# A change to a kernel

A Trainium2 kernel in Tile. Each change is traced through the code before it is run; then its result is given, and at the end why.

## The inputs

From the reference program:

~~~python
D_MODEL = 2048
BATCH = 1
SEQ = 512
DEPTH = 1
MIX_WIDTH = D_MODEL
HG_DK = 128
HG_DV = 128
HG_HEADS = (MIX_WIDTH // 2) // HG_DV
HG_K = HG_HEADS * HG_DK
HG_V = HG_HEADS * HG_DV
GDN_DK = 128
GDN_DV = 128
GDN_HEADS = (MIX_WIDTH - HG_V) // GDN_DV
GDN_K = GDN_HEADS * GDN_DK
GDN_V = GDN_HEADS * GDN_DV
CONV_W = 4
CHUNK = 64
D_FF = 4 * D_MODEL
N_DIR = 2
EPS = 1e-6
IN_SPLITS = (HG_K, HG_K, HG_K, HG_V, HG_V,
             GDN_K, GDN_K, GDN_V, GDN_V,
             N_DIR * GDN_HEADS, N_DIR * GDN_HEADS)
IN_COLS = sum(IN_SPLITS)
kernel_name = "hymba_style_hgrn2_gated_deltanet_encoder_layer"
_first_inputs = setup_inputs
_narrow_inputs = setup_inputs
~~~

The reference program's inputs, by name, type and shape:

~~~text
x: float32 [1, 512, 2048]
norm1_w: float32 [1, 2048]
w_in: float32 [1, 2048, 9248]
hg_lb_logits_fwd: float32 [2, 1024]
hg_lb_logits_bwd: float32 [2, 1024]
hg_norm_w: float32 [1, 128]
gdn_conv_w: float32 [1, 4, 3072]
gdn_a_log: float32 [1, 2, 8]
gdn_dt_bias: float32 [1, 2, 8]
gdn_norm_w: float32 [1, 128]
w_out: float32 [1, 2048, 2048]
norm2_w: float32 [1, 2048]
w_mlp_in: float32 [1, 2048, 8192]
w_mlp_out: float32 [1, 8192, 2048]
final_norm_w: float32 [2048]
~~~

## The kernel

This version passes the check below.

~~~python
from contextlib import ExitStack
import concourse.bass as bass
from concourse import mybir
from concourse._compat import with_exitstack
from concourse.masks import make_identity
F32 = mybir.dt.float32
F32R = mybir.dt.float32r
I32 = mybir.dt.int32
AF = mybir.ActivationFunctionType
ALU = mybir.AluOpType
AX = mybir.AxisListType
PSUM = bass.MemoryType.PSUM
DRAM = bass.MemoryType.DRAM
P = 128
T = 512
NT = T // P
D = 2048
KT = D // P
FF = 4 * D
HD = 128
NH = 8
EPS = 1e-6
BIG = 1e30
DK_SCALE = HD ** -0.5
HQ, HFF, HFB, HI, HG, GQ, GK, GV, GZ, GB = (i * 1024 for i in range(10))
@with_exitstack
def encoder_layer_kernel(ctx, tc, x, norm1_w, w_in, lb_fwd, lb_bwd, hg_norm_w, conv_w,
                         a_log, dt_bias, gdn_norm_w, w_out, norm2_w, w_mlp_in, w_mlp_out,
                         final_norm_w, out, dbg=None):
    nc = tc.nc
    act, dve, pool, pe, sp = nc.scalar, nc.vector, nc.gpsimd, nc.tensor, nc.sync
    x = x[0]
    w_in, w_out, w_mlp_in, w_mlp_out = w_in[0], w_out[0], w_mlp_in[0], w_mlp_out[0]
    out = out[0]
    def show(name, ap):
        if dbg and name in dbg:
            sp.dma_start(dbg[name], ap)
    def after(later, first):
        tc.add_manual_dep(getattr(later, "ins", later), getattr(first, "ins", first).name,
                          mybir.DependencyInfo(mybir.DependencyClass.NoSync, mybir.DependencyReason.DATA),
                          reason="issue order")
    const = ctx.enter_context(tc.tile_pool(name="const", bufs=1))
    big = ctx.enter_context(tc.tile_pool(name="big", bufs=1))
    wp = ctx.enter_context(tc.tile_pool(name="wp", bufs=1))
    small = ctx.enter_context(tc.tile_pool(name="small", bufs=2))
    psp = ctx.enter_context(tc.tile_pool(name="psp", bufs=2, space=PSUM))
    psm = ctx.enter_context(tc.tile_pool(name="psm", bufs=6, space=PSUM))
    dram = ctx.enter_context(tc.tile_pool(name="dram", bufs=1, space=DRAM))
    RAW_BUFS, HL_BUFS = 3, 3
    SUB_RATE = 800.0
    def bank(name):
        return psm.tile([P, 512], F32, tag="mx", name=name)
    def pbank(name):
        return psp.tile([P, 512], F32, tag="pj", name=name)
    def split(raw, name):
        wh = wp.tile([P, 1024], F32R, tag="wh", name="wh_" + name, bufs=HL_BUFS)
        wl = wp.tile([P, 1024], F32R, tag="wl", name="wl_" + name, bufs=HL_BUFS)
        act.activation(wh, raw, AF.Copy)
        dve.tensor_tensor(wl, raw, wh.bitcast(F32), ALU.subtract)
        return wh, wl
    def load_cols(w, k0, c0, name):
        with tc.high_priority():
            raw = wp.tile([P, 1024], F32, tag="raw", name="raw_" + name, bufs=RAW_BUFS)
            ld = sp.dma_start(raw.rearrange("p (k c) -> p k c", c=P),
                              w[k0 * P:(k0 + 8) * P, c0:c0 + P].rearrange("(k p) c -> p k c", p=P))
            if name.startswith("gk0"):
                after(ld, x_last)
            wh, wl = split(raw, name)
        return wh.rearrange("p (k c) -> p k c", c=P), wl.rearrange("p (k c) -> p k c", c=P)
    def load_rows(w, k0, c0, name):
        with tc.high_priority():
            raw = wp.tile([P, 1024], F32, tag="raw", name="raw_" + name, bufs=RAW_BUFS)
            sp.dma_start(raw.rearrange("p (k c) -> p k c", c=512),
                         w[k0 * P:(k0 + 2) * P, c0:c0 + 512].rearrange("(k p) c -> p k c", p=P))
            wh, wl = split(raw, name)
        return wh.rearrange("p (k c) -> p k c", c=512), wl.rearrange("p (k c) -> p k c", c=512)
    def mm3(ps, ah, al, bh, bl, start, stop):
        pe.matmul(ps, ah, bh, start=start, stop=False)
        pe.matmul(ps, ah, bl, start=False, stop=False)
        return pe.matmul(ps, al, bh, start=False, stop=stop)
    def project(w, c0, rh, rl, name, width=P, between=None):
        ps = pbank("pj_" + name)
        for half in range(2):
            if width == P:
                wh, wl = load_cols(w, half * 8, c0, f"{name}_{half}")
            else:
                with tc.high_priority():
                    raw = wp.tile([P, 1024], F32, tag="raw", name=f"raw_{name}_{half}", bufs=RAW_BUFS)
                    rv = raw.rearrange("p (k c) -> p k c", c=P)
                    pool.memset(rv, 0.0)
                    ld = sp.dma_start(rv[:, :, 0:width], w[half * 1024:(half + 1) * 1024,
                                                           c0:c0 + width].rearrange("(k p) c -> p k c", p=P))
                    after(ld, x_last)
                    wh, wl = split(raw, f"{name}_{half}")
                wh = wh.rearrange("p (k c) -> p k c", c=P)
                wl = wl.rearrange("p (k c) -> p k c", c=P)
            for quarter in range(2):
                for j in range(quarter * 4, quarter * 4 + 4):
                    k = half * 8 + j
                    if between is not None:
                        between(k)
                    mm3(ps, wh[:, j], wl[:, j], rh[:, k], rl[:, k], k == 0, k == KT - 1)
                yield ps
    x_in = [big.tile([P, 2, D], F32, tag=tg, name="x_" + tg) for tg in ("B00", "B10")]
    xs = [x_in[t // 2][:, t % 2] for t in range(NT)]
    with tc.high_priority():
        for t in range(NT):
            for i in range(2):
                x_last = sp.dma_start(xs[t][:, i * 1024:(i + 1) * 1024],
                                      x[t * P:(t + 1) * P, i * 1024:(i + 1) * 1024])
    ident = const.tile([P, P], F32, name="ident")
    make_identity(nc, ident)
    eps_c = const.tile([P, 1], F32, name="eps_c")
    dve.memset(eps_c, EPS)
    mhalf = const.tile([P, 1], F32, name="mhalf")
    dve.memset(mhalf, -0.5)
    phalf = const.tile([P, 1], F32, name="phalf")
    dve.memset(phalf, 0.5)
    vec = const.tile([P, 66], F32, name="vec")
    N1, N2, LBF, LBB, HGN, GDN = 0, 16, 32, 48, 64, 65
    ph1 = ExitStack()
    c1 = ph1.enter_context(tc.tile_pool(name="c1", bufs=1))
    wk = ph1.enter_context(tc.tile_pool(name="wk", bufs=1))
    WK_BUFS = 20
    def work(name):
        return wk.tile([P, 512], F32, tag="w", name=name, bufs=WK_BUFS)
    def v4(ap):
        return ap.rearrange("p (n t) -> p n t", t=P)
    convc = c1.tile([P, 96], F32, name="convc")
    lbc = c1.tile([P, 4, 8], F32, name="lbc")
    def small_vectors():
        rows = work("vrows")
        act.dma_start(rows[0:16, 0:P], norm1_w[0].rearrange("(k p) -> k p", p=P))
        act.dma_start(rows[16:32, 0:P], norm2_w[0].rearrange("(k p) -> k p", p=P))
        act.dma_start(rows[32:48, 0:P], lb_fwd.rearrange("r (k p) -> (r k) p", p=P))
        act.dma_start(rows[48:64, 0:P], lb_bwd.rearrange("r (k p) -> (r k) p", p=P))
        act.dma_start(rows[64:65, 0:P], hg_norm_w)
        act.dma_start(rows[65:66, 0:P], gdn_norm_w)
        act.dma_start(rows[0:96, P:2 * P], conv_w[0].rearrange("w (k p) -> (w k) p", p=P))
        pv = bank("pvec")
        pe.transpose(out=pv[:, 0:66], in_=rows[0:66, 0:P], identity=ident[0:66, 0:66])
        pe.transpose(out=pv[:, 128:224], in_=rows[0:96, P:2 * P], identity=ident[0:96, 0:96])
        dve.tensor_copy(vec, pv[:, 0:66])
        dve.tensor_copy(convc, pv[:, 128:224])
    def lower_bounds():
        mx = small.tile([P, 8], F32, name="lbmx")
        e0 = small.tile([P, 8], F32, name="lbe0")
        e1 = small.tile([P, 8], F32, name="lbe1")
        for d, base in ((0, LBF), (1, LBB)):
            l0, l1 = vec[:, base:base + 8], vec[:, base + 8:base + 16]
            dve.tensor_tensor(mx, l0, l1, ALU.max)
            dve.tensor_tensor(e0, l0, mx, ALU.subtract)
            dve.tensor_tensor(e1, l1, mx, ALU.subtract)
            act.activation(e0, e0, AF.Exp)
            act.activation(e1, e1, AF.Exp)
            dve.tensor_tensor(e1, e0, e1, ALU.add)
            dve.reciprocal(e1, e1)
            dve.tensor_tensor(lbc[:, 2 * d], e0, e1, ALU.mult)
            dve.tensor_scalar(lbc[:, 2 * d + 1], lbc[:, 2 * d], -1.0, 1.0, ALU.mult, ALU.add)
    hh = big.tile([P, KT, T], F32R, tag="A0", name="hh")
    hl = big.tile([P, KT, T], F32R, tag="A1", name="hl")
    def rms_scale(ss, n, width, name, post=None):
        r = small.tile([P, n], F32, name="rs_" + name, tag=f"rs{n}", bufs=4)
        dve.tensor_scalar(r, ss, 1.0 / width, EPS, ALU.mult, ALU.add)
        return r, pool.tensor_tensor(r, r, mhalf.to_broadcast([P, n]), ALU.pow)
    def row_norms():
        for t in range(NT):
            ss = small.tile([P, 4], F32, name=f"ss1_{t}", tag="ss1")
            for q in range(4):
                junk = work(f"sq_{t}_{q}")
                xq = xs[t][:, q * 512:(q + 1) * 512]
                if q % 2 == 0:
                    act.activation(junk, xq, AF.Square, accum_out=ss[:, q:q + 1])
                else:
                    dve.scalar_tensor_tensor(junk, xq, 1.0, xq, ALU.mult, ALU.mult, accum_out=ss[:, q:q + 1])
            s1 = small.tile([P, 1], F32, name=f"s1_{t}", tag="s1")
            dve.tensor_reduce(s1, ss, AX.X, ALU.add)
            r, last_pow = rms_scale(s1, 1, D, f"n1_{t}")
            dve.tensor_scalar(xs[t], xs[t], r, None, ALU.mult)
        return last_pow
    def h_transposes(ks):
        bs = [bank(f"tr1_{k}") for k in ks]
        for t in range(NT):
            for k, ps in zip(ks, bs):
                pe.transpose(out=ps[:, t * P:(t + 1) * P], in_=xs[t][:, k * P:(k + 1) * P], identity=ident)
        for k, ps in zip(ks, bs):
            act.activation(hh[:, k], ps, AF.Copy, scale=vec[:, N1 + k:N1 + k + 1])
            dve.scalar_tensor_tensor(hl[:, k], ps, vec[:, N1 + k:N1 + k + 1], hh[:, k].bitcast(F32),
                                     ALU.mult, ALU.subtract)
    ctx.enter_context(tc.manual_schedule(engines={mybir.EngineType.PE}))
    with tc.high_priority():
        small_vectors()
        x_pow = row_norms()
    tris = v4(work("tris"))
    up, lo, zero = tris[:, 0], tris[:, 1], tris[:, 2]
    upi = c1.tile([P, P], I32, name="upi")
    loi = c1.tile([P, P], I32, name="loi")
    neg_up = c1.tile([P, P], F32, name="neg_up")
    neg_lo = c1.tile([P, P], F32, name="neg_lo")
    pos_lo = c1.tile([P, P], F32, name="pos_lo")
    rst = c1.tile([P, T], F32, name="rst")
    def tri(dst, src, fill, lower, strict=False):
        s = -1 if lower else 1
        pool.affine_select(dst, src, pattern=[[s, P]], compare_op=ALU.is_gt if strict else ALU.is_ge,
                           fill=fill, base=0, channel_multiplier=-s)
    one = c1.tile([P, P], F32, name="one")
    def masks():
        pool.memset(one, 1.0)
        pool.memset(zero, 0.0)
        tri(up, one, 0.0, False)
        tri(lo, one, 0.0, True)
        dve.tensor_copy(upi, up)
        dve.tensor_copy(loi, lo)
        tri(neg_up, zero, -BIG, False)
        tri(neg_lo, zero, -BIG, True)
        tri(pos_lo, zero, BIG, True)
        pool.memset(rst, 1.0)
        pool.memset(rst[:, 0:T:32], 0.0)
    masks()
    CF64, CF128, WBF, SFX, CB64, CB128, WAB, PFX, TOTF, TOTB = range(10)
    beta = c1.tile([P, NT, 16], F32, name="beta")
    cum = c1.tile([P, 10, NT, 8], F32, name="cum")
    gdec = c1.tile([P, 6, NT, 8], F32, name="gdec")
    EGF, EGB, KSF, KSB, DLF, DLB = range(6)
    gc_rows = dram.tile([16, T], F32, name="gc_rows")
    def decays():
        yield "ba"
        pba = banks_of.pop("ba")
        ba = work("ba")
        act.activation(ba[0:32, :], pba[0:32, :], AF.Copy)
        yield 1
        pn = bank("pban")
        for n in range(NT):
            pe.transpose(out=pn[:, n * 32:(n + 1) * 32], in_=ba[0:32, n * P:(n + 1) * P],
                         identity=ident[0:32, 0:32])
        nat = pn[:, 0:128].rearrange("p (n c) -> p n c", c=32)
        act.activation(beta, nat[:, :, 0:16], AF.Sigmoid)
        dtb = small.tile([P, 16], F32, name="dtb")
        nal = small.tile([P, 16], F32, name="nal")
        sp.dma_start(dtb, dt_bias.rearrange("o d h -> o (d h)").to_broadcast([P, 16]))
        sp.dma_start(nal, a_log.rearrange("o d h -> o (d h)").to_broadcast([P, 16]))
        ebase = small.tile([P, 1], F32, name="ebase")
        dve.memset(ebase, 2.718281828459045)
        after(pool.tensor_tensor(nal, ebase.to_broadcast([P, 16]), nal, ALU.pow), x_pow)
        tw = work("sp")
        t5 = tw[:, 0:5 * 64].rearrange("p (i n c) -> p i n c", i=5, c=16)
        xa, e, s, s2, acc = (t5[:, i] for i in range(5))
        b16 = dtb.unsqueeze(1).to_broadcast([P, NT, 16])
        dve.tensor_tensor(xa, nat[:, :, 16:32], b16, ALU.add)
        dve.tensor_scalar(e, xa, -1.0, None, ALU.mult)
        dve.tensor_tensor(e, e, xa, ALU.min)
        act.activation(e, e, AF.Exp)
        dve.tensor_scalar(s, e, 2.0, None, ALU.add)
        dve.reciprocal(s, s)
        dve.tensor_tensor(s, e, s, ALU.mult)
        dve.tensor_tensor(s2, s, s, ALU.mult)
        dve.tensor_scalar(acc, s2, 1.0 / 17, None, ALU.mult)
        for c in (15, 13, 11, 9, 7, 5, 3):
            dve.scalar_tensor_tensor(acc, acc, 1.0 / c, s2, ALU.add, ALU.mult)
        dve.scalar_tensor_tensor(acc, acc, 1.0, s, ALU.add, ALU.mult)
        dve.tensor_scalar(xa, xa, 0.0, None, ALU.max)
        dve.scalar_tensor_tensor(acc, acc, 2.0, xa, ALU.mult, ALU.add)
        dve.tensor_scalar(nal, nal, -1.0, None, ALU.mult)
        g = c1.tile([P, NT, 16], F32, name="g")
        dve.tensor_tensor(g, acc, nal.unsqueeze(1).to_broadcast([P, NT, 16]), ALU.mult)
        show("beta", beta.rearrange("p n c -> p (n c)"))
        show("g", g.rearrange("p n c -> p (n c)"))
        yield 4
        cw = [work("cm0"), work("cm1")]
        cm = [v4(cw[0])[:, i] for i in range(4)] + [v4(cw[1])[:, i] for i in range(4)]
        upb, lob, wbf, wab, ups, los = cm[:6]
        pool.tensor_copy(upb, up)
        pool.memset(upb[0:64, 64:128], 0.0)
        pool.tensor_copy(lob, lo)
        pool.memset(lob[64:128, 0:64], 0.0)
        tri(los, one, 0.0, True, strict=True)
        tri(ups, one, 0.0, False, strict=True)
        pool.tensor_copy(wbf, upb)
        pool.tensor_scalar(wbf[0:64, 0:64], los[0:64, 0:64], -1.0, None, ALU.mult)
        pool.tensor_copy(wab, lob)
        pool.tensor_scalar(wab[64:128, 64:128], ups[64:128, 64:128], -1.0, None, ALU.mult)
        pc = bank("pcum")
        for i, (m, d) in enumerate(((upb, 0), (up, 0), (wbf, 0), (los, 0), (lob, 1), (lo, 1), (wab, 1),
                                    (ups, 1), (one, 0), (one, 1))):
            pe.matmul(pc[:, i * 32:(i + 1) * 32], m, g[:, :, d * 8:(d + 1) * 8], start=True, stop=True)
        dve.tensor_copy(cum, pc[:, 0:320].rearrange("p (i n h) -> p i n h", i=10, h=8))
        for i, j in ((EGF, CF128), (EGB, CB128), (KSF, SFX), (KSB, PFX), (DLF, TOTF), (DLB, TOTB)):
            act.activation(gdec[:, i], cum[:, j], AF.Exp)
        for d, m in ((0, upb), (1, lob)):
            pr = bank(f"prow{d}")
            for n in range(NT):
                pe.matmul(pr[0:8, n * P:(n + 1) * P], g[:, n, d * 8:(d + 1) * 8], m, start=True, stop=True)
            rw = work(f"rowsb{d}")
            act.activation(rw[0:8, :], pr[0:8, :], AF.Copy)
            sp.dma_start(gc_rows[d * 8:(d + 1) * 8, :], rw[0:8, :])
        show("cum", cum.rearrange("p i n h -> p (i n h)"))
        yield 0
    def conv_silu(ps, ch, name):
        y = work("cv_" + name)
        w = [convc[:, 24 * j + ch:24 * j + ch + 1] for j in range(4)]
        act.activation(y, ps, AF.Copy, scale=w[2])
        dve.scalar_tensor_tensor(y[:, 2:T], ps[:, 0:T - 2], w[0], y[:, 2:T], ALU.mult, ALU.add)
        dve.scalar_tensor_tensor(y[:, 1:T], ps[:, 0:T - 1], w[1], y[:, 1:T], ALU.mult, ALU.add)
        dve.scalar_tensor_tensor(y[:, 0:T - 1], ps[:, 1:T], w[3], y[:, 0:T - 1], ALU.mult, ALU.add)
        act.activation(y, y, AF.Silu)
        return y
    k_sp = dram.tile([NH, P, T], F32, name="k_sp")
    m_sp = dram.tile([P, 64, 64], F32, name="m_sp")
    c_sp = dram.tile([2, NH, NT, 64, 64], F32, name="c_sp")
    x_sp = dram.tile([P, 64, 64], F32, name="x_sp")
    xt_sp = dram.tile([P, 64, 64], F32, name="xt_sp")
    ccol = c1.tile([P, 2, NT, 8], F32, name="ccol")
    ssk = c1.tile([P, NT, 8], F32, name="ssk")
    def bcast_rows(d, h, name):
        gb = work(name)
        sp.dma_start(gb, gc_rows[d * 8 + h:d * 8 + h + 1, :].to_broadcast([P, T]))
        return gb
    def decay_matrix(gb, wa, wb, mask, sign, h):
        for n in range(NT):
            for half, w in ((0, wa), (1, wb)):
                c = n * P + half * 64
                dve.scalar_tensor_tensor(gb[:, c:c + 64], gb[:, c:c + 64], cum[:, w, n, h:h + 1],
                                         mask[:, half * 64:half * 64 + 64], ALU.subtract, ALU.add)
        act.activation(gb, gb, AF.Exp, scale=sign)
    def delta_first(h):
        yield f"gk{h}"
        k = conv_silu(banks_of.pop(f"gk{h}"), NH + h, f"k{h}")
        sp.dma_start(k_sp[h], k)
        yield 2
        yield ("decays",)
        gbs = [bcast_rows(d, h, f"gb1_{d}_{h}") for d in range(2)]
        decay_matrix(gbs[0], CF128, CF64, pos_lo, -1.0, h)
        decay_matrix(gbs[1], WAB, CB64, neg_lo, 1.0, h)
        yield 2
        G = bank(f"G{h}")
        for n in range(NT):
            c = slice(n * P, (n + 1) * P)
            pe.matmul(G[:, c], k[:, c], k[:, c], start=True, stop=True)
        junk = work(f"junk{h}")
        for n in range(NT):
            c = slice(n * P, (n + 1) * P)
            dve.scalar_tensor_tensor(junk[:, c], G[:, c], 1.0, ident, ALU.mult, ALU.mult,
                                     accum_out=ssk[:, n, h:h + 1])
        rk2 = small.tile([P, NT], F32, name=f"rk2_{h}", tag="rk2")
        dve.tensor_scalar(rk2, ssk[:, :, h], EPS, None, ALU.add)
        dve.reciprocal(rk2, rk2)
        nck = small.tile([P, 2, NT], F32, name=f"nck_{h}", tag="nck")
        for d in range(2):
            dve.tensor_tensor(ccol[:, d, :, h], beta[:, :, d * 8 + h], rk2, ALU.mult)
            dve.tensor_scalar(nck[:, d], ccol[:, d, :, h], -1.0, None, ALU.mult)
        for d in range(2):
            gb = gbs[d]
            for n in range(NT):
                c = slice(n * P, (n + 1) * P)
                dve.scalar_tensor_tensor(gb[:, c], G[:, c], nck[:, d, n:n + 1], gb[:, c], ALU.mult, ALU.mult)
            p0 = d * 64 + h * 8
            g4 = v4(gb)
            for a in range(2):
                r = slice(a * 64, a * 64 + 64)
                sp.dma_start(m_sp[p0 + a:p0 + 8:2].rearrange("n r c -> r n c"), g4[r, :, r])
            sp.dma_start(c_sp[d, h].rearrange("n r c -> r n c"), g4[64:128, :, 0:64])
        yield 0
    def substitution():
        Y = big.tile([P, 64, 64], F32, tag="B10", name="Y")
        prod = wk.tile([P, 1024], F32, name="prod")
        with tc.high_priority():
            sp.dma_start(Y[0:64], m_sp[0:64])
            sp.dma_start(Y[64:128], m_sp[64:128])
        for j in range(1, 63):
            n = 63 - j
            pv = prod[:, 0:n * j].rearrange("p (i c) -> p i c", c=j)
            dve.tensor_tensor(pv, Y[:, j:j + 1, 0:j].to_broadcast([P, n, j]),
                              Y[:, j + 1:64, j:j + 1].to_broadcast([P, n, j]), ALU.mult)
            dve.tensor_tensor(Y[:, j + 1:64, 0:j], Y[:, j + 1:64, 0:j], pv, ALU.add)
            yield 2 * (n * j + 70)
        pool.memset(Y.rearrange("p r c -> p (r c)")[:, 0:4096:65], 1.0)
        sp.dma_start(x_sp, Y)
        for q in range(8):
            xt = work(f"xt{q}")
            xv = xt.rearrange("p (c r) -> p c r", r=64)
            act.activation(xv, Y[:, :, q * 8:(q + 1) * 8].rearrange("p r c -> p c r"), AF.Copy)
            sp.dma_start(xt_sp[:, q * 8:(q + 1) * 8, :], xv)
        yield 0
    mixh = big.tile([P, NH, T], F32, tag="B00", name="mixh")
    def head_norm(o, qcol, wcol, dst, name):
        o4 = v4(o)
        ss = small.tile([P, NT], F32, name="oss_" + name, tag="oss")
        on = work("on_" + name)
        for n in range(NT):
            act.activation(v4(on)[:, n], o4[:, n], AF.Square, accum_out=ss[:, n:n + 1])
        r = small.tile([P, NT], F32, name="orr_" + name, tag="orr")
        if qcol is None:
            dve.tensor_scalar(r, ss, DK_SCALE * DK_SCALE / HD, EPS, ALU.mult, ALU.add)
            pool.tensor_tensor(r, r, mhalf.to_broadcast([P, NT]), ALU.pow)
            dve.tensor_scalar(r, r, DK_SCALE, None, ALU.mult)
        else:
            dve.tensor_tensor(r, qcol, qcol, ALU.mult)
            dve.tensor_tensor(r, r, ss, ALU.mult)
            dve.tensor_scalar(r, r, 1.0 / HD, EPS, ALU.mult, ALU.add)
            pool.tensor_tensor(r, r, mhalf.to_broadcast([P, NT]), ALU.pow)
            dve.tensor_tensor(r, r, qcol, ALU.mult)
        dve.tensor_tensor(v4(on), o4, r.unsqueeze(2).to_broadcast([P, NT, P]), ALU.mult)
        yield 3
        act.activation(dst, transpose4(on, "on_" + name), AF.Copy, scale=wcol)
    def transpose4(src, name):
        pt = bank("tr_" + name)
        for n in range(NT):
            pe.transpose(out=pt[:, n * P:(n + 1) * P], in_=src[:, n * P:(n + 1) * P], identity=ident)
        return pt
    amf = c1.tile([P, NT, P], F32, name="amf")
    amb = c1.tile([P, NT, P], F32, name="amb")
    pool.memset(amf, 0.0)
    pool.memset(amb, 0.0)
    def b32(ap):
        return ap.rearrange("p (b j) -> p b j", j=32)
    def pairs(ap, j):
        return ap.rearrange("p (m two j) -> p m two j", two=2, j=j)
    class Direction:
        pass
    def hgrn_gates(h, d, pf, q):
        lbv, oml = lbc[:, 2 * d, h:h + 1], lbc[:, 2 * d + 1, h:h + 1]
        s1, s2 = work(f"s1_{d}_{h}"), work(f"s2_{d}_{h}")
        act.activation(s1, pf, AF.Sigmoid)
        act.activation(s2, pf, AF.Sigmoid, scale=-1.0)
        act.activation(s1, s1, AF.Ln, scale=oml, bias=lbv)
        c, cr, cl = work(f"c_{d}_{h}"), work(f"cr_{d}_{h}"), work(f"cl_{d}_{h}")
        if d == 0:
            dve.tensor_tensor_scan(c, rst, s1, 0.0, ALU.mult, ALU.add)
        else:
            dve.tensor_tensor_scan(c[:, ::-1], rst, s1[:, ::-1], 0.0, ALU.mult, ALU.add)
        ref = 15 if d == 0 else 16
        last = 31 if d == 0 else 0
        c32 = b32(c)
        dve.tensor_tensor(b32(cr), c32, c32[:, :, ref:ref + 1].to_broadcast([P, 16, 32]), ALU.subtract)
        dve.tensor_tensor(b32(cl), c32, c32[:, :, last:last + 1].to_broadcast([P, 16, 32]), ALU.subtract)
        r = Direction()
        r.d = d
        r.first, r.second = (0, 1) if d == 0 else (1, 0)
        r.dl32 = small.tile([P, 16], F32, name=f"dl32_{d}_{h}", tag="dl32", bufs=4)
        act.activation(s1, cr, AF.Exp)
        act.activation(cr, cr, AF.Exp, scale=-1.0)
        act.activation(cl, cl, AF.Exp, scale=-1.0)
        act.activation(r.dl32, c32[:, :, last], AF.Exp)
        act.activation(c, c, AF.Exp)
        dve.tensor_tensor(s1, q, s1, ALU.mult)
        dve.scalar_tensor_tensor(cr, s2, oml, cr, ALU.mult, ALU.mult)
        dve.tensor_tensor(c, q, c, ALU.mult)
        dve.scalar_tensor_tensor(cl, s2, oml, cl, ALU.mult, ALU.mult)
        r.qp, r.kp, r.qi, r.ks = s1, cr, c, cl
        return r
    def hgrn_extend(h, r, size, dl, name):
        n = T // (2 * size)
        dl2 = dl.rearrange("p (m two) -> p m two", two=2)
        qv, kv = pairs(r.qi, size), pairs(r.ks, size)
        dve.tensor_tensor(qv[:, :, r.second], qv[:, :, r.second],
                          dl2[:, :, r.first:r.first + 1].to_broadcast([P, n, size]), ALU.mult)
        dve.tensor_tensor(kv[:, :, r.first], kv[:, :, r.first],
                          dl2[:, :, r.second:r.second + 1].to_broadcast([P, n, size]), ALU.mult)
        out_dl = small.tile([P, n], F32, name=f"{name}_{r.d}_{h}", tag=name, bufs=4)
        dve.tensor_tensor(out_dl, dl2[:, :, 0], dl2[:, :, 1], ALU.mult)
        return out_dl
    def hgrn_scores_32(h, r):
        r.A = bank(f"A_{r.d}_{h}")
        for n in range(NT):
            b = n * P
            pe.matmul(r.A[:, b:b + P], r.kp[:, b:b + P], r.qp[:, b:b + P], start=True, stop=True)
            for a in range(2):
                s0, t0 = 64 * a + 32 * r.first, 64 * a + 32 * r.second
                pe.matmul(r.A[s0:s0 + 32, b + t0:b + t0 + 32], r.ks[:, b + s0:b + s0 + 32],
                          r.qi[:, b + t0:b + t0 + 32], start=True, stop=True)
        r.dl64 = hgrn_extend(h, r, 32, r.dl32, "dl64")
    def hgrn_scores_64(h, r):
        s0, t0 = 64 * r.first, 64 * r.second
        for n in range(NT):
            b = n * P
            pe.matmul(r.A[s0:s0 + 64, b + t0:b + t0 + 64], r.ks[:, b + s0:b + s0 + 64],
                      r.qi[:, b + t0:b + t0 + 64], start=True, stop=True)
        dve.copy_predicated((amf, amb)[r.d], (upi, loi)[r.d].unsqueeze(1).to_broadcast([P, NT, P]), v4(r.A))
        r.dl128 = hgrn_extend(h, r, 64, r.dl64, "dl128")
    def hgrn_states(h, r, v):
        KV = bank(f"KV_{r.d}_{h}")
        order = (0, 1, 2) if r.d == 0 else (3, 2, 1)
        for n in order:
            c = slice(n * P, (n + 1) * P)
            pe.matmul(KV[:, c], r.kn[:, c], v[:, c], start=True, stop=True)
        r.S = work(f"S_{r.d}_{h}")
        prev = None
        for n in order:
            c = slice(n * P, (n + 1) * P)
            if prev is None:
                act.activation(r.S[:, c], KV[:, c], AF.Copy)
            else:
                dve.scalar_tensor_tensor(r.S[:, c], r.S[:, prev], r.dl128[:, n:n + 1], KV[:, c], ALU.mult, ALU.add)
            prev = c
    def hgrn_keys(h, r):
        kps = transpose4(r.ks, f"ks_{r.d}_{h}")
        r.kn = work(f"kn_{r.d}_{h}")
        act.activation(r.kn, kps, AF.Copy)
    def hgrn_head(h):
        yield f"hq{h}"
        pq = banks_of.pop(f"hq{h}")
        q = work(f"hq{h}")
        act.activation(q, pq, AF.Sigmoid)
        dve.tensor_tensor(q, q, pq, ALU.mult)
        yield f"hff{h}"
        f = hgrn_gates(h, 0, banks_of.pop(f"hff{h}"), q)
        yield f"hfb{h}"
        b = hgrn_gates(h, 1, banks_of.pop(f"hfb{h}"), q)
        yield 1
        hgrn_scores_32(h, f)
        yield 1
        hgrn_scores_64(h, f)
        yield f"hi{h}"
        vT = work(f"vT{h}")
        act.activation(vT, banks_of.pop(f"hi{h}"), AF.Copy)
        hgrn_keys(h, f)
        hgrn_scores_32(h, b)
        yield 1
        v = work(f"vn{h}")
        act.activation(v, transpose4(vT, f"v{h}"), AF.Copy)
        hgrn_scores_64(h, b)
        yield 1
        hgrn_states(h, f, v)
        yield 1
        hgrn_keys(h, b)
        at = work(f"at{h}")
        dve.tensor_tensor(v4(at), amf, amb, ALU.add)
        yield 1
        hgrn_states(h, b, v)
        yield 1
        o = bank(f"o{h}")
        for n in range(NT):
            c = slice(n * P, (n + 1) * P)
            pe.matmul(o[:, c], at[:, c], v[:, c], start=(n == 0), stop=False, skip_group_check=True)
            if n > 0:
                pe.matmul(o[:, c], f.qi[:, c], f.S[:, (n - 1) * P:n * P], start=False, stop=(n == 3),
                          skip_group_check=True)
        yield 1
        for n in range(NT - 1):
            c = slice(n * P, (n + 1) * P)
            pe.matmul(o[:, c], b.qi[:, c], b.S[:, (n + 1) * P:(n + 2) * P], start=False, stop=True,
                      skip_group_check=True)
        yield from head_norm(o, None, vec[:, HGN:HGN + 1], mixh[:, h], f"hg{h}")
        yield 0
    def delta_second(h):
        k = work(f"kr{h}")
        sp.dma_start(k, k_sp[h])
        tf = wk.tile([P, NT, P], F32, name=f"tf{h}", tag="tf", bufs=2)
        tb = wk.tile([P, NT, P], F32, name=f"tb{h}", tag="tb", bufs=2)
        pool.memset(tf[64:128, :, 0:64], 0.0)
        pool.memset(tb[0:64, :, 64:128], 0.0)
        ex = wk.tile([P, NT, 64], F32, name=f"ex{h}", tag="ex", bufs=1)
        cc = wk.tile([P, 2, NT, 64], F32, name=f"cc{h}", tag="cc", bufs=1)
        pf0, pb0 = h * 8, 64 + h * 8
        blk = lambda d_, p_: d_[p_:p_ + 8 - (p_ % 8):2].rearrange("n r c -> r n c")
        sp.dma_start(tf[0:64, :, 0:64], blk(xt_sp, pf0))
        sp.dma_start(tf[64:128, :, 64:128], blk(xt_sp, pf0 + 1))
        sp.dma_start(tb[0:64, :, 0:64], blk(x_sp, pb0))
        sp.dma_start(tb[64:128, :, 64:128], blk(x_sp, pb0 + 1))
        sp.dma_start(ex[0:64], blk(x_sp, pf0))
        sp.dma_start(ex[64:128], blk(xt_sp, pb0 + 1))
        for d in range(2):
            sp.dma_start(cc[64:128, d], c_sp[d, h].rearrange("n r c -> r n c"))
        df, db = bcast_rows(0, h, f"gb2_0_{h}"), bcast_rows(1, h, f"gb2_1_{h}")
        yield f"gq{h}"
        q = conv_silu(banks_of.pop(f"gq{h}"), h, f"q{h}")
        b, a = slice(64, 128), slice(0, 64)
        ym = bank(f"ym{h}")
        for n in range(NT):
            pe.matmul(ym[a, n * 64:n * 64 + 64], cc[b, 0, n], tf[b, n, b], start=True, stop=True)
            pe.matmul(ym[a, 256 + n * 64:256 + n * 64 + 64], cc[b, 1, n], ex[b, n], start=True, stop=True)
        ys = work(f"ys{h}")
        act.activation(ys[a, :], ym[a, :], AF.Copy)
        decay_matrix(df, CF64, WBF, neg_up, 1.0, h)
        decay_matrix(db, WAB, CB64, neg_lo, 1.0, h)
        yield 2
        kps = transpose4(k, f"gk{h}")
        ksf, ksb = work(f"ksf{h}"), work(f"ksb{h}")
        col4 = lambda ap: ap.unsqueeze(2).to_broadcast([P, NT, P])
        dve.tensor_tensor(v4(ksf), v4(kps), col4(gdec[:, KSF, :, h]), ALU.mult)
        dve.tensor_tensor(v4(ksb), v4(kps), col4(gdec[:, KSB, :, h]), ALU.mult)
        cols = small.tile([P, 6, NT], F32, name=f"cols{h}", tag="cols")
        rk, irk, af, cef, ceb, rq = (cols[:, i] for i in range(6))
        dve.tensor_scalar(rk, ssk[:, :, h], EPS, None, ALU.add)
        pool.tensor_tensor(irk, rk, phalf.to_broadcast([P, NT]), ALU.pow)
        pool.tensor_tensor(rk, rk, mhalf.to_broadcast([P, NT]), ALU.pow)
        dve.tensor_tensor(af, beta[:, :, h], rk, ALU.mult)
        dve.scalar_tensor_tensor(cef, ccol[:, 0, :, h], -1.0, gdec[:, EGF, :, h], ALU.mult, ALU.mult)
        dve.tensor_scalar(ceb, gdec[:, EGB, :, h], -1.0, None, ALU.mult)
        cb = ccol[:, 1, :, h]
        yield 1
        zm = bank(f"zm{h}")
        for n in range(NT):
            pe.matmul(zm[a, n * 64:n * 64 + 64], ex[a, n], ys[a, n * 64:n * 64 + 64], start=True, stop=True)
            pe.matmul(zm[b, n * 64:n * 64 + 64], ys[a, 256 + n * 64:256 + n * 64 + 64], tb[a, n, a],
                      start=True, stop=True)
        act.activation(tf[a, :, b], zm[a, 0:256].rearrange("p (n c) -> p n c", c=64), AF.Copy)
        act.activation(tb[b, :, a], zm[b, 0:256].rearrange("p (n c) -> p n c", c=64), AF.Copy)
        yield f"gv{h}"
        vT = conv_silu(banks_of.pop(f"gv{h}"), 2 * NH + h, f"v{h}")
        Pt = bank(f"Pt{h}")
        for n in range(NT):
            c = slice(n * P, (n + 1) * P)
            pe.matmul(Pt[:, c], k[:, c], q[:, c], start=True, stop=True)
        dve.tensor_tensor(df, df, Pt, ALU.mult)
        dve.tensor_tensor(db, db, Pt, ALU.mult)
        q2 = work(f"q2{h}")
        act.activation(q2, q, AF.Square)
        yield 2
        pss = bank(f"pss{h}")
        for n in range(NT):
            pe.matmul(pss[:, n:n + 1], q2[:, n * P:(n + 1) * P], one[:, 0:1], start=True, stop=True)
        dve.tensor_scalar(rq, pss[:, 0:NT], EPS, None, ALU.add)
        pool.tensor_tensor(rq, rq, mhalf.to_broadcast([P, NT]), ALU.pow)
        dve.tensor_scalar(rq, rq, DK_SCALE, None, ALU.mult)
        vps = transpose4(vT, f"gv{h}")
        rvf, rvb = work(f"rvf{h}"), work(f"rvb{h}")
        dve.tensor_tensor(v4(rvf), v4(vps), col4(af), ALU.mult)
        dve.tensor_tensor(v4(rvb), v4(vps), col4(irk), ALU.mult)
        yield 2
        o = bank(f"go{h}")
        stb = [bank(f"st{d}_{h}") for d in range(2)]
        oi = [work(f"oi{d}_{h}") for d in range(2)]
        S = [None, None]
        for i in range(NT):
            R, V, cs = [None, None], [None, None], [None, None]
            for d in range(2):
                n = i if d == 0 else NT - 1 - i
                c = cs[d] = slice(n * P, (n + 1) * P)
                st, rv = stb[d], (rvf, rvb)[d]
                if i == 0:
                    R[d] = rv[:, c]
                    continue
                pe.matmul(st[:, 0:128], k[:, c], S[d], start=True, stop=True)
                pe.matmul(st[:, 128:256], q[:, c], S[d], start=True, stop=True)
                R[d] = wk.tile([P, P], F32, name=f"R{d}_{i}_{h}", tag="R", bufs=3)
                dve.scalar_tensor_tensor(R[d], st[:, 0:128], (cef, ceb)[d][:, n:n + 1], rv[:, c],
                                         ALU.mult, ALU.add)
                act.activation(oi[d][:, c], st[:, 128:256], AF.Copy,
                               scale=gdec[:, (EGF, EGB)[d], n, h:h + 1])
            if i > 0:
                yield 1
            for d in range(2):
                n = i if d == 0 else NT - 1 - i
                pe.matmul(stb[d][:, 256:384], (tf, tb)[d][:, n], R[d], start=True, stop=True)
                V[d] = wk.tile([P, P], F32, name=f"V{d}_{i}_{h}", tag="V", bufs=3)
                act.activation(V[d], stb[d][:, 256:384], AF.Copy, scale=1.0 if d == 0 else cb[:, n:n + 1])
            yield 1
            if i < NT - 1:
                for d in range(2):
                    n = i if d == 0 else NT - 1 - i
                    st = stb[d]
                    pe.matmul(st[:, 384:512], (ksf, ksb)[d][:, cs[d]], V[d], start=True, stop=True)
                    Sn = wk.tile([P, P], F32, name=f"S{d}_{i}_{h}", tag="S", bufs=5)
                    if i == 0:
                        dve.tensor_copy(Sn, st[:, 384:512])
                    else:
                        dve.scalar_tensor_tensor(Sn, S[d], gdec[:, (DLF, DLB)[d], n, h:h + 1], st[:, 384:512],
                                                 ALU.mult, ALU.add)
                    S[d] = Sn
            for d in range(2):
                pe.matmul(o[:, cs[d]], (df, db)[d][:, cs[d]], V[d], start=(i == 0 and d == 0), stop=True,
                          skip_group_check=True)
            if i < NT - 1:
                yield 1
        osb = work(f"osb{h}")
        dve.tensor_tensor(osb[:, 128:512], o[:, 128:512], oi[0][:, 128:512], ALU.add)
        act.activation(osb[:, 0:128], o[:, 0:128], AF.Copy)
        dve.tensor_tensor(osb[:, 0:384], osb[:, 0:384], oi[1][:, 0:384], ALU.add)
        yield from head_norm(osb, rq, vec[:, GDN:GDN + 1], mix["g"][:, h], f"gd{h}")
        yield 0
    def gate(name, dst):
        yield name
        pz = banks_of.pop(name)
        s = work("gt_" + name)
        act.activation(s, pz, AF.Silu)
        yield ("head", name)
        dve.tensor_tensor(dst(), dst(), s, ALU.mult)
        yield 0
    banks_of, done, mix = {}, set(), {}
    running = []
    class Job:
        def __init__(self, gen, name):
            self.gen, self.name, self.wait, self.need = gen, name, 0, None
        def step(self):
            if self.need is not None:
                if self.need not in done:
                    return True
                self.need = None
            elif self.wait > 0:
                self.wait -= 1
                if self.wait > 0:
                    return True
            y = next(self.gen, None)
            if y is None or y == 0:
                done.add(("end", self.name))
                return False
            if isinstance(y, int):
                self.wait = y
            else:
                self.need = y if isinstance(y, str) else ("end", GATED[y[1]] if len(y) == 2 else y[0])
                if self.need in done:
                    return self.step()
            return True
    def advance():
        for job in list(running):
            if not job.step():
                running.remove(job)
    def start(gen, name):
        job = Job(gen, name)
        running.append(job)
        if not job.step():
            running.remove(job)
    def column_tile(name, c0, width=P, between=None):
        for i, ps in enumerate(project(w_in, c0, hh, hl, name, width, between)):
            if i == 3:
                banks_of[name] = ps
                done.add(name)
            if steps_after is not None:
                steps_after()
            advance()
    GATED = {}
    for h in range(NH):
        GATED[f"gg{h}"] = f"hgrn{h}"
        GATED[f"gz{h}"] = f"delta{h}"
    steps_after = None
    start(decays(), "decays")
    with tc.high_priority():
        h_transposes(range(0, 6))
    column_tile("ba", GB, 32, lambda k: h_transposes([k + 5]) if 0 < k < 11 else None)
    lower_bounds()
    show("hh", hh.bitcast(F32).rearrange("p k t -> p (k t)"))
    for h in range(NH):
        start(delta_first(h), f"first{h}")
        column_tile(f"gk{h}", GK + h * P)
    sub = substitution()
    budget = [0.0]
    def substitute():
        budget[0] += SUB_RATE
        while budget[0] > 0:
            c = next(sub, None)
            if c is None:
                return
            budget[0] -= c
    for h in range(NH):
        start(hgrn_head(h), f"hgrn{h}")
        for nm, c0 in (("hq", HQ), ("hff", HFF), ("hfb", HFB), ("hi", HI)):
            column_tile(f"{nm}{h}", c0 + h * P)
            if h == 0 and nm == "hq":
                steps_after = substitute
    for _ in sub:
        pass
    steps_after = None
    mix["g"] = big.tile([P, NH, T], F32, tag="B10", name="mixg")
    gates = [(f"gg{h}", HG + h * P, lambda h=h: mixh[:, h]) for h in range(NH)]
    gates += [(f"gz{h}", GZ + h * P, lambda h=h: mix["g"][:, h]) for h in range(NH)]
    LATE = 5
    def one_gate():
        nm, c0, dst = gates.pop(0)
        start(gate(nm, dst), nm)
        column_tile(nm, c0)
    early = len(gates) - LATE
    for h in range(NH):
        start(delta_second(h), f"delta{h}")
        column_tile(f"gq{h}", GQ + h * P)
        column_tile(f"gv{h}", GV + h * P)
        while early > 0 and len(gates) - LATE > early * (NH - 1 - h) // NH:
            one_gate()
    while gates:
        one_gate()
    while running:
        advance()
    show("oh", mixh.rearrange("p k t -> p (k t)"))
    show("og", mix["g"].rearrange("p k t -> p (k t)"))
    mh = big.tile([P, KT, T], F32R, tag="A0", name="mh")
    ml = big.tile([P, KT, T], F32R, tag="A1", name="ml")
    for k in range(KT):
        src = mixh[:, k] if k < NH else mix["g"][:, k - NH]
        act.activation(mh[:, k], src, AF.Copy)
        dve.tensor_tensor(ml[:, k], src, mh[:, k].bitcast(F32), ALU.subtract)
    ph1.close()
    ph2 = ctx.enter_context(tc.tile_pool(name="ph2", bufs=1))
    h2h = ph2.tile([P, KT, T], F32R, name="h2h")
    h2l = ph2.tile([P, KT, T], F32R, name="h2l")
    x2 = [big.tile([P, 2, D], F32, tag=tg, name="x2_" + tg) for tg in ("B00", "B10")]
    def x2v(t, g):
        return x2[t // 2][:, t % 2, g * 512:(g + 1) * 512]
    ss2 = const.tile([P, NT, 4], F32, name="ss2")
    ss3 = const.tile([P, NT, 4], F32, name="ss3")
    r2 = const.tile([P, NT], F32, name="r2")
    def h2_tile(k):
        g, j = k // 4, k % 4
        pt = (pbank if k < 12 else bank)(f"tr2_{k}")
        for t in range(NT):
            pe.transpose(out=pt[:, t * P:(t + 1) * P], in_=x2v(t, g)[:, j * P:(j + 1) * P], identity=ident)
        act.activation(h2h[:, k], pt, AF.Copy, scale=vec[:, N2 + k:N2 + k + 1])
        dve.scalar_tensor_tensor(h2l[:, k], pt, vec[:, N2 + k:N2 + k + 1], h2h[:, k].bitcast(F32),
                                 ALU.mult, ALU.subtract)
    for t in range(NT):
        for i in range(2):
            sp.dma_start(x2[t // 2][:, t % 2, i * 1024:(i + 1) * 1024],
                         x[t * P:(t + 1) * P, i * 1024:(i + 1) * 1024])
    for g in range(4):
        banks = [bank(f"wo_{g}_{t}") for t in range(NT)]
        for kk in range(KT // 2):
            wh, wl = load_rows(w_out, kk * 2, g * 512, f"wo{g}_{kk}")
            for j in range(2):
                k = kk * 2 + j
                for t in range(NT):
                    mm3(banks[t], mh[:, k, t * P:(t + 1) * P], ml[:, k, t * P:(t + 1) * P], wh[:, j], wl[:, j],
                        k == 0, k == KT - 1)
            if g > 0 and kk % 2 == 1:
                h2_tile((g - 1) * 4 + kk // 2)
        for t in range(NT):
            dve.tensor_tensor(x2v(t, g), x2v(t, g), banks[t], ALU.add)
            jk = ph2.tile([P, 512], F32, tag="xr", name=f"jk_{g}_{t}", bufs=2)
            act.activation(jk, x2v(t, g), AF.Square, accum_out=ss2[:, t, g:g + 1])
    for t in range(NT):
        show(f"x2_{t}", x2[t // 2][:, t % 2])
    dve.tensor_reduce(r2, ss2, AX.X, ALU.add)
    dve.tensor_scalar(r2, r2, 1.0 / D, EPS, ALU.mult, ALU.add)
    dve.reciprocal(r2, r2)
    FB = 8
    NB = FF // (FB * P)
    def hidden(hid, f, pa, name):
        rl = ph2.tile([P, T], F32, tag="rl", name="rl" + name, bufs=2)
        act.activation(rl, pa, AF.Relu)
        dve.tensor_tensor(rl, rl, rl, ALU.mult)
        act.activation(hid[:, 0, f], rl, AF.Copy)
        dve.tensor_tensor(hid[:, 1, f], rl, hid[:, 0, f].bitcast(F32), ALU.subtract)
    def finish(fb, g, t, ps):
        dve.scalar_tensor_tensor(x2v(t, g), ps, r2[:, t:t + 1], x2v(t, g), ALU.mult, ALU.add)
        if fb == NB - 1:
            jk = ph2.tile([P, 512], F32, tag="xr", name=f"jk3_{g}_{t}", bufs=2)
            act.activation(jk, x2v(t, g), AF.Square, accum_out=ss3[:, t, g:g + 1])
    def last_norm(t):
        s3 = small.tile([P, 1], F32, name=f"s3_{t}", tag="s3")
        dve.tensor_reduce(s3, ss3[:, t], AX.X, ALU.add)
        r, _ = rms_scale(s3, 1, D, f"n3_{t}")
        for i in range(2):
            xv = x2[t // 2][:, t % 2, i * 1024:(i + 1) * 1024]
            dve.scalar_tensor_tensor(xv, xv, r, fw[i], ALU.mult, ALU.mult)
            sp.dma_start(out[t * P:(t + 1) * P, i * 1024:(i + 1) * 1024], xv)
    def hid_mm(ps, hid, f, t, wh, wl):
        c = slice(t * P, (t + 1) * P)
        mm3(ps, hid[:, 0, f, c], hid[:, 1, f, c], wh, wl, f == 0, f == FB - 1)
    for fb in range(NB):
        hid = big.tile([P, 2, FB, T], F32R, tag=f"A{fb % 2}", name=f"hid{fb}")
        tiles = [project(w_mlp_in, (fb * FB + f) * P, h2h, h2l, f"mi{fb}_{f}") for f in range(FB)]
        if fb == 0:
            for _ in range(3):
                next(tiles[0])
            h2_tile(12)
            next(tiles[1])
            for k in (13, 14, 15):
                h2_tile(k)
            next(tiles[1])
        for f in range(FB):
            for pa in tiles[f]:
                pass
            hidden(hid, f, pa, f"{fb}_{f}")
        for g in range(4):
            if fb == NB - 1 and g == 3:
                break
            banks = [bank(f"mo{fb}_{g}_{t}") for t in range(NT)]
            for kk in range(FB // 2):
                wh, wl = load_rows(w_mlp_out, fb * FB + kk * 2, g * 512, f"mo{fb}_{g}_{kk}")
                for j in range(2):
                    for t in range(NT):
                        hid_mm(banks[t], hid, kk * 2 + j, t, wh[:, j], wl[:, j])
            for t in range(NT):
                finish(fb, g, t, banks[t])
    wlast = big.tile([P, 2, FB, 512], F32R, tag=f"A{NB % 2}", name="wlast")
    for kk in range(FB // 2):
        k0 = (NB - 1) * FB + kk * 2
        raw = wp.tile([P, 1024], F32, tag="raw", name=f"raw_last{kk}", bufs=RAW_BUFS)
        sp.dma_start(raw.rearrange("p (k c) -> p k c", c=512),
                     w_mlp_out[k0 * P:(k0 + 2) * P, 1536:2048].rearrange("(k p) c -> p k c", p=P))
        dst = wlast[:, :, kk * 2:kk * 2 + 2].rearrange("p s k c -> p s (k c)")
        act.activation(dst[:, 0], raw, AF.Copy)
        dve.tensor_tensor(dst[:, 1], raw, dst[:, 0].bitcast(F32), ALU.subtract)
    fw = [wp.tile([P, 1024], F32, tag="raw", name=f"fw{i}", bufs=RAW_BUFS) for i in range(2)]
    for i in range(2):
        sp.dma_start(fw[i], final_norm_w[i * 1024:(i + 1) * 1024].unsqueeze(0).to_broadcast([P, 1024]))
    for t in range(NT):
        ps = bank(f"last{t}")
        for f in range(FB):
            hid_mm(ps, hid, f, t, wlast[:, 0, f], wlast[:, 1, f])
        finish(NB - 1, 3, t, ps)
        last_norm(t)
_INS = ['x', 'norm1_w', 'w_in', 'hg_lb_logits_fwd', 'hg_lb_logits_bwd', 'hg_norm_w', 'gdn_conv_w',
        'gdn_a_log', 'gdn_dt_bias', 'gdn_norm_w', 'w_out', 'norm2_w', 'w_mlp_in', 'w_mlp_out', 'final_norm_w']
_OUTS = [((1, 512, 2048), 'float32')]
def kernel(**inputs):
    import numpy as _np
    import concourse.bacc as _bacc
    import concourse.tile as _tile
    from concourse import mybir as _mybir
    from concourse.bass_utils import run_bass_kernel_spmd as _run
    nc = _bacc.Bacc("TRN2", target_bir_lowering=False, num_devices=1)
    arrays, args = {}, []
    for name in _INS:
        a = _np.ascontiguousarray(inputs[name])
        arrays[f"in_{name}_dram"] = a
        args.append(nc.dram_tensor(f"in_{name}_dram", a.shape, _mybir.dt.from_np(a.dtype), kind="ExternalInput").ap())
    for i, (shape, dtype) in enumerate(_OUTS):
        dt = _mybir.dt.from_np(_np.dtype(dtype))
        args.append(nc.dram_tensor(f"out_{i}_dram", shape, dt, kind="ExternalOutput").ap())
    with _tile.TileContext(nc) as tc:
        encoder_layer_kernel(tc, *args)
    r = _run(nc, [arrays], core_ids=[0])
    got = tuple(r.results[0][f"out_{i}_dram"] for i in range(len(_OUTS)))
    return got[0]
~~~

## The check

Each version is built for the chip and then run in the instruction-level simulator with its race detector on. The run must end, and the outputs must be finite and agree with the reference within bounds. A version can fail by a data race, a semaphore race, a deadlock, NaN or inf, wrong values, a read of memory that it has not written, or a refusal by the build. The simulator fills memory that was never written with NaN and refuses most reads of bytes that still belong to an earlier tile. Tile gives a tile its slot at its first write; tiles of one tag take their slots in the order in which the code first writes them, while other ready work may be reordered; a deadlock over slots is found when the kernel is built.

## Change 1, to the kernel above

~~~diff
--- before.py
+++ after.py
@@ -331,7 +331,7 @@
         gbs = [bcast_rows(d, h, f"gb1_{d}_{h}") for d in range(2)]
         decay_matrix(gbs[0], CF128, CF64, pos_lo, -1.0, h)
         decay_matrix(gbs[1], WAB, CB64, neg_lo, 1.0, h)
-        yield 2
+        yield 3
         G = bank(f"G{h}")
         for n in range(NT):
             c = slice(n * P, (n + 1) * P)
@@ -513,9 +513,9 @@
         yield f"hi{h}"
         vT = work(f"vT{h}")
         act.activation(vT, banks_of.pop(f"hi{h}"), AF.Copy)
-        hgrn_keys(h, f)
         hgrn_scores_32(h, b)
         yield 1
+        hgrn_keys(h, f)
         v = work(f"vn{h}")
         act.activation(v, transpose4(vT, f"v{h}"), AF.Copy)
         hgrn_scores_64(h, b)
~~~

### Trace

1. Hunk 1: in `delta_first`, the `yield 2` after the two `decay_matrix` calls becomes `yield 3`. It delays by one scheduling step the block that writes bank `G{h}`, `junk{h}`, `ssk`, `ccol`, DRAM `m_sp` and DRAM `c_sp`; `k` and the two `gb1` slots (tag "w") live longer. Hunk 2: in `hgrn_head`, `hgrn_keys(h, f)` moves past `hgrn_scores_32(h, b)` and one `yield 1`. It touches bank `tr_ks_0_h`, work tile `kn_0_h` and bank `A_1_h` (tag "mx", 6 slots).

2. Step rule for hunk 1. `self.wait = y` stores the number; each `advance()` does `self.wait -= 1` and returns while it is above 0. So `yield 2` resumes at the second following advance and `yield 3` at the third. Each `column_tile` makes four advances (two halves, two quarters), called A1 to A4 here.

3. First trip, h=0. `decays` resumes after "ba" at ba A4, `yield 1` resumes at gk0 A1, `yield 4` at gk1 A1, where it ends. `delta_first(0)` runs its convolution at gk0 A4, since `done.add(name)` at i==3 precedes `advance()`. Its `yield 2` resumes at gk1 A2; the need from `("decays",)` is `("end", "decays")`, which is already in `done`, so `return self.step()` runs straight on to the broadcasts and decay matrices. The G block ran at gk1 A4; now it runs at gk2 A1. `gc_rows` is already written, so nothing is lost here.

4. Middle trip, h=3: convolution at gk3 A4, decay matrices at gk4 A2, G block at gk5 A1 rather than gk4 A4. At most one further `k` tile overlaps, so about four "w" slots in this stage against 20. The slot question closes on `WK_BUFS = 20`.

5. Last trip, h=7: convolution at gk7 A4. The next column tile is hq0. A1 lowers the wait to 1, A2 runs the decay matrices and sets the new wait of 3, A3 leaves 2, A4 leaves 1. The hq0 tile returns with the G block of head 7 not yet traced. With the old value it ran at hq0 A4, the last advance of that tile.

6. Who reads those bytes next? After hq0 returns, `if h == 0 and nm == "hq": steps_after = substitute`. In hff0, i=0, the order is `steps_after()` first and `advance()` second. `substitute` adds 800 to the budget and calls `next(sub, None)`, which enters `substitution` and issues `sp.dma_start(Y[0:64], m_sp[0:64])` and `sp.dma_start(Y[64:128], m_sp[64:128])`. Only then does `advance()` reach head 7's G block.

7. Which rows are missing? For h=7, `p0 = d * 64 + h * 8` gives 56 and 120, and `m_sp[p0 + a:p0 + 8:2]` covers rows 56..63 and 120..127. `m_sp` is a fresh DRAM tile whose only writes are in `delta_first`. Rows 0..55 and 64..119 are written by heads 0 to 6: head 6's block runs at hq0 A1. Rows 56..63 and 120..127 are read before any write.

8. Could dependency tracking repair the order? It derives dependencies from accesses in traced order, so a read traced first makes the later write wait for the read. The `tc.high_priority()` around the loads does not invert that. Nothing reloads `Y`, so the substitution multiplies the unwritten content in partitions 56..63 and 120..127, stores it to `x_sp`, and `delta_second(7)` loads it into `tf`, `tb` and `ex`. In the simulator those bytes are NaN.

9. Other outputs of the delayed block: `c_sp`, `ssk` and `ccol` are read only in `delta_second`, which starts after all `hgrn_head` columns; these close on program order.

10. Hunk 2: does anything alter `f.ks` between the old and new place? `hgrn_scores_32(h, b)` and its `hgrn_extend` touch `b.ks` and `b.qi` only. The last change to `f.ks` is the extend in `hgrn_scores_64(h, f)`, before both places. `r.kn` is written before `hgrn_states(h, f, v)` one step later. This closes.

11. Banks in hunk 2: `A_1_h` is now open while `tr_ks_0_h` and `tr_v{h}` are filled, each drained by one ScalarE copy. The new order holds three "mx" banks here, and neither transpose drain waits on `A_1_h`. Six slots leave room; no circular wait appears.

12. Weighing: hunk 2 is harmless. Hunk 1 makes the load of `Y` precede head 7's stores to `m_sp` on every schedule, since the Python order fixes it. The first fault is the read of never-written DRAM rows 56..63; NaN in the substitution and output would be its consequence. The forecast is a failure by an unwritten read.

Verdict before the run: it reads memory that it has not written, or goes out of bounds (chance of passing: 3 in 100).

### Result

The version produced NaN or inf.

~~~text
NonfiniteError: m_sp_212 has 32768 nan elements, 12.5%
~~~

## Trying a fix

Steps 6 and 7 found it. The message's 32768 elements are rows 56..63 of `m_sp[0:64]`, 8 * 64 * 64, and 12.5% of that source's 262144. The repair must trace head 7's stores before `substitution` loads `Y`; arming it after hff0 keeps `yield 3`.

~~~diff
--- before.py
+++ after.py
@@ -747,5 +747,5 @@
         for nm, c0 in (("hq", HQ), ("hff", HFF), ("hfb", HFB), ("hi", HI)):
             column_tile(f"{nm}{h}", c0 + h * P)
-            if h == 0 and nm == "hq":
+            if h == 0 and nm == "hff":
                 steps_after = substitute
     for _ in sub:
~~~

Head 7's block runs at hff0 A1, and the first `substitute` call now comes at hfb0 A1, so both loads of `Y` follow all stores to `m_sp`. The budget needs about 92008 / 800, or 116 calls, and 120 remain; the drain loop covers any rest. The eight `xt` tiles now meet head 7's forward gate tiles, roughly 13 of 20 "w" slots. A slot deadlock or a hidden fault is a small risk. Chance of passing: 93 in 100.

The patched version passed the check.

The run confirms that the moved hook restores the order and that the later start builds without a slot deadlock; the patched version was not run on a chip. The patch cures the fault and keeps both hunks. It gives up substitution steps during hff0, and the hook still goes by position. Calling `advance()` before `steps_after()` in `column_tile` is another place to mend, which was not run. Hunk 2 was not tested alone.

## Why change 1 failed

The rule is trace order: a load of `m_sp` depends only on the stores traced before it, and a store traced later has to wait for the load. Nothing in `substitution` or `substitute` tests that `delta_first` has ended. Before the change, only the count protected these lines: `yield 2` put head 7's block at the last advance of hq0, just before the hook was set.

A chip would be harmed too (not run): `Y` would take whatever DRAM held for head 7, and nothing reloads it.

The trace in hindsight. The forecast was right about the event: steps 5 to 7 decided it.

Step 8 leaves out `xt_sp`: the substitution also stores `Y` transposed there, and `tf` and the upper half of `ex` are loaded from it, not from `x_sp`. The unwritten content spreads all the same.

Step 9 is false where it says "read only in `delta_second`". `delta_first` also reads `ssk[:, :, h]` for `rk2` and `ccol[:, d, :, h]` for `nck`, in the same block, so nothing changes.

Step 10 is false where it says "touch `b.ks` and `b.qi` only". `hgrn_scores_32` also reads `r.kp`, `r.qp` and `r.dl32`, and writes `r.A` and `r.dl64`; `f.ks` is still untouched.

Step 11 did not fully count the room in six slots across other jobs; the patched version keeps hunk 2 and passes, which settles it for that version.

To carry over. When a `yield` count in a step-scheduled generator changes, replay the last trip to its new advance and check that every consumer started by position rather than by a completion test, as `substitute` was, is still traced after the last producer's stores.
